# A change to a kernel

A Trainium2 kernel in raw Bass. Each change is traced through the code before it is run; then its result is given, and at the end why.

## The inputs

From the reference program:

~~~python
D_MODEL = 1024
BATCH = 1
SEQ = 512
DEPTH = 2
GRID_W = 64
CTX_LEN = 256
N_MIXERS = 3
N_MOD = 9
EPS = 1e-6
ROPE_BASE = 10000.0
D_FF = 128 * ((8 * D_MODEL + 3 * 128 - 1) // (3 * 128))
MLA_HEADS = D_MODEL // 128
MLA_NOPE = 128
MLA_ROPE = 64
MLA_V = 128
MLA_Q_RANK = 3 * D_MODEL // 8
MLA_KV_RANK = D_MODEL // 4
Q_BLOCK = 128
RET_HEADS = D_MODEL // 256
RET_DK = 256
RET_DV = 512
RET_CHUNK = 128
S5_GROUP = 16
S5_GROUPS = D_MODEL // S5_GROUP
S5_STATE = 64
S5_CHUNK = 128
DT_MIN = 1e-3
DT_MAX = 1e-1
N_MLA = (DEPTH + N_MIXERS - 1) // N_MIXERS
N_RET = (DEPTH + N_MIXERS - 2) // N_MIXERS
N_S5 = (DEPTH + N_MIXERS - 3) // N_MIXERS
kernel_name = 'hybrid_mla_retention_s5_dit'
~~~

The reference program's inputs, by name, type and shape:

~~~text
x: float32 [1, 512, 1024]
c: float32 [1, 1024]
ctx: float32 [1, 256, 1024]
c_ctx: float32 [1024]
ada_w: float32 [2, 1024, 9216]
ada_b: float32 [2, 9216]
norm_g: float32 [2, 3, 1024]
ffn_w_in: float32 [2, 2, 1024, 5632]
ffn_w_out: float32 [2, 2, 2816, 1024]
mla_w_in: float32 [1, 1024, 704]
mla_q_norm: float32 [1, 384]
mla_kv_norm: float32 [1, 256]
mla_w_uq: float32 [1, 384, 1536]
mla_w_ukv: float32 [1, 256, 2048]
mla_q_gain: float32 [1, 192]
mla_k_gain: float32 [1, 192]
mla_w_o: float32 [1, 1024, 1024]
ret_w_in: float32 [1, 1024, 6144]
ret_log1m_gamma: float32 [1, 2, 4]
ret_gn_gain: float32 [1, 2048]
ret_w_o: float32 [1, 2048, 1024]
s5_lam_re: float32 [0, 2, 64, 64]
s5_lam_im: float32 [0, 2, 64, 64]
s5_log_dt: float32 [0, 2, 64]
s5_b_re: float32 [0, 2, 64, 64, 16]
s5_b_im: float32 [0, 2, 64, 64, 16]
s5_c_re: float32 [0, 2, 64, 16, 64]
s5_c_im: float32 [0, 2, 64, 16, 64]
s5_d: float32 [0, 1024]
s5_glu_w: float32 [0, 1024, 2048]
s5_glu_b: float32 [0, 2048]
~~~

## The kernel

This version passes the check below. Parts that the changes do not touch are left out, as marked.

~~~python
from contextlib import ExitStack, contextmanager
import numpy as np
import concourse.bass as bass
from concourse import mybir
F32 = mybir.dt.float32
F32R = mybir.dt.float32r
ACT = mybir.ActivationFunctionType
ALU = mybir.AluOpType
AX_X = mybir.AxisListType.X
P = 128
D = 1024
KD = D // P
S, L = 512, 256
T = S + L
D_FF = P * ((8 * D + 3 * P - 1) // (3 * P))
BLOCKS = D_FF // (2 * P)
UNIT = 2048
N_MOD = 9
EPS = 1e-6
HEADS, NOPE, ROPE, DV = 8, 128, 64, 128
Q_RANK, KV_RANK = 384, 256
PAIRS = HEADS // 2
# ... lines 23 to 34 left out
Y_SETS = ((6, 7), (0, 2), (3, 5))
STREAMS = ((0, S), (S, L))
_cols = {}
_at = 0
for _name, _n in (("c", KD * 2), ("ada_b", 2 * N_MOD * KD), ("norm_g", 6 * KD * 2), ("q_norm", 3), ("kv_norm", 2),
                  ("qg_nope", 1), ("qg_rope", 1), ("kg_nope", 1), ("kg_rope", 1), ("gn", 16), ("log1m", 8)):
# ... lines 41 to 46 stand in the diff
        self.n, self.i, self.per = {}, None, {}
    def ahead(self, sem, n):
        k = self.n.get(sem.name, 0) + n
        if self.i is None or not self.per.get(sem.name):
            return k
        return self.i * self.per[sem.name] + k
    def next(self, sem, n=1):
        v = self.ahead(sem, n)
        self.n[sem.name] = self.n.get(sem.name, 0) + n
        return v
    @contextmanager
    def loop(self, eng, times, per):
        before = dict(self.n)
        self.per = {s.name: v for s, v in per.items()}
        with eng.Fori(0, times) as i:
            self.i = i
            yield i
        took = {k: v - before.get(k, 0) for k, v in self.n.items() if v != before.get(k, 0)}
        assert took == self.per, f"an iteration takes {took}"
        for k, v in took.items():
            self.n[k] = before.get(k, 0) + v * times
        self.i, self.per = None, {}
def build(nc, weights, ada, vecs, consts, x_in, rope_mla, rope_ret, dist_in, out):
    with ExitStack() as ctx:
        def sb(name, shape, dt=F32, where=ctx):
            return where.enter_context(nc.sbuf_tensor(name, shape, dt))
        def sem(name):
            return ctx.enter_context(nc.semaphore(name))
        ps = ctx.enter_context(nc.psum_tensor("ps", [P, 8, 512], F32))
        h = sb("h", [P, KD, T])
        xnh = sb("xnh", [P, KD, T], F32R)
        xnl = sb("xnl", [P, KD, T], F32R)
# ... lines 79 to 88 stand in the diff
        c_act = sb("c_act", [P, KD, 32])
        lg = sb("lg", [P, 5, 8])
        row = sb("row", [P, 3, 2])
        eps = sb("eps", [P, 1])
        def v(name):
# ... lines 94 to 96 left out
        hidh = sb("hidh", [P, 2, 2, T], F32R, ffn_mem)
# ... lines 98 to 102 left out
        ada_rows = sb("ada_rows", [P, ADA_PER, 256], F32, ffn_mem)
        ffn_mem.close()
        mla_mem = ExitStack()
        cqn = sb("cqn", [P, 2, 3, T], F32R, mla_mem)
        ckvn = sb("ckvn", [P, 2, 2, T], F32R, mla_mem)
        krr = sb("krr", [P, 2, T], F32R, mla_mem)
        qrr = sb("qrr", [P, 2, T], F32R, mla_mem)
        qn = sb("qn", [P, 2, 2, T], F32R, mla_mem)
        kn = sb("kn", [P, 2, 2, T], F32R, mla_mem)
# ... lines 112 to 117 stand in the diff
        rk = sb("rk", [P, 2, 2, T], F32R, ret_mem)
        rv = sb("rv", [P, 2, 6, 256], F32R, ret_mem)
        st = sb("st", [P, 2, 6, S], F32R, ret_mem)
        cr = sb("cr", [P, 2, S], F32, ret_mem)
        dist = sb("dist", [P, DIST_W], F32, ret_mem)
        dec = sb("dec", [P, 4, S], F32, ret_mem)
        rt = sb("rt", [P, 3, S], F32, ret_mem)
        rrs = sb("rrs", [P, S], F32, ret_mem)
# ... lines 126 to 133 left out
        loaded, x_loaded = sem("loaded"), sem("x_loaded")
        raw_full = [sem(f"raw_full{s}") for s in range(2)]
        w_hi = [sem(f"w_hi{s}") for s in range(2)]
        w_ready = [sem(f"w_ready{s}") for s in range(2)]
        ada_full = [sem(f"ada_full{s}") for s in range(2)]
        ada_used, ada_part, ada_row = sem("ada_used"), sem("ada_part"), sem("ada_row")
        ada_psum, ada_evac = sem("ada_psum"), sem("ada_evac")
        tab_full = sem("tab_full")
        dve_step = sem("dve_step")
        setup_done = sem("setup_done")
        sq_done, sq_added, ms_full, std_done = sem("sq_done"), sem("sq_added"), sem("ms_full"), sem("std_done")
        rms_ready, rms_full = sem("rms_ready"), sem("rms_full")
        prod_done, xn_hi, xn_ready = sem("prod_done"), sem("xn_hi"), sem("xn_ready")
        glu_full, silu_done, hid_done = sem("glu_full"), sem("silu_done"), sem("hid_done")
# ... lines 148 to 153 stand in the diff
        s_full, max_done, exp_done, p_done = sem("s_full"), sem("max_done"), sem("exp_done"), sem("p_done")
        pt_full, pt_hi, pt_ready = sem("pt_full"), sem("pt_hi"), sem("pt_ready")
        o_full, o_hi, o_ready = sem("o_full"), sem("o_hi"), sem("o_ready")
        lg_ready, lg_step = sem("lg_ready"), sem("lg_step")
        dec_exp, dec_done = sem("dec_exp"), sem("dec_done")
        qk_full, qk_val, qk_hi, qk_ready = sem("qk_full"), sem("qk_val"), sem("qk_hi"), sem("qk_ready")
        sc_full, sc_val, sc_hi, sc_ready = sem("sc_full"), sem("sc_val"), sem("sc_hi"), sem("sc_ready")
        osum_ready, mu_full, cen_done = sem("osum_ready"), sem("mu_full"), sem("cen_done")
        vsq_done, vsq_added, var_full, rstd_done = sem("vsq_done"), sem("vsq_added"), sem("var_full"), sem("rstd_done")
        g_full, g_silu, g_val, g_hi, g_ready = sem("g_full"), sem("g_silu"), sem("g_val"), sem("g_hi"), sem("g_ready")
        stored = sem("stored")
# ... lines 165 to 171 left out
        def _(sp):
            c = Count()
            sp.dma_start(vec[:], vecs).then_inc(loaded, 16)
            sp.dma_start(mats[:], consts).then_inc(loaded, 16)
# ... lines 176 to 178 left out
            with c.loop(sp, (N_UNITS - 2) // 2, {w_ready[0]: 1, w_ready[1]: 1}) as i:
                for s in range(2):
                    sp.wait_ge(w_ready[s], c.next(w_ready[s]))
                    sp.dma_start(raw[:, s, :], weights[bass.ds(i * 2 + (2 + s), 1)].rearrange("u p e -> (u p) e")
                                 ).then_inc(raw_full[s], 16)
            if N_UNITS % 2:
                sp.wait_ge(w_ready[0], c.next(w_ready[0]))
# ... lines 186 to 192 left out
        def _(pool):
# ... lines 194 to 208 left out
            pool.wait_ge(xn_ready, c.next(xn_ready, KD))
            pool.dma_start(cs[:], rope_mla).then_inc(tab_full, 16)
            pool.wait_ge(xn_ready, c.next(xn_ready, KD))
# ... lines 212 to 214 left out
            pool.wait_ge(xn_ready, c.next(xn_ready, 2 * KD))
# ... lines 216 to 218 left out
        def _(pe):
            c = Count()
            mm = nc.tensor.matmul
            def three(dst, lhs, rhs, first, last, rows=slice(0, P)):
                mm(dst, lhs[1][rows], rhs[0][rows], start=first, stop=False)
                mm(dst, lhs[0][rows], rhs[1][rows], start=False, stop=False)
                return mm(dst, lhs[0][rows], rhs[0][rows], start=False, stop=last)
            def w(s, a, n=P):
                return wh[:, s, a:a + n], wl[:, s, a:a + n]
            def xn(k, a, n):
                return xnh[:, k, a:a + n], xnl[:, k, a:a + n]
# ... lines 230 to 239 left out
            def ada_turn():
                pe.wait_ge(ada_row, c.next(ada_row))
                for u in range(ADA_PER):
                    for j in range(2):
                        at = 256 + 4 * u + 2 * j
                        ins = mm(ps[:, 4, at:at + 2], ada_rows[:, u, j * P:j * P + P], pick, start=True, stop=True)
                ins.then_inc(ada_psum, 1)
# ... lines 247 to 253 stand in the diff
                n, m = n_tok // 4, P // halves
                for i in range(halves):
                    for g in range(4):
                        col = 2 * g + i
                        for bank, t0, t1 in ((banks[0], 0, S), (banks[1], S, T)):
                            a, b = max(t0, g * n), min(t1, g * n + n)
                            if a < b:
                                ins = mm(ps[m * i:m * i + m, bank, a - t0:b - t0],
                                         quarter[:, col:col + 1].to_broadcast([P, m]), inv[:, a - g * n:b - g * n],
                                         start=True, stop=True)
                return ins
            def mean_square():
                pe.wait_ge(sq_added, c.next(sq_added, KD))
                quarter_sums(7, L, ssum, T).then_inc(ms_full, 1)
                pe.wait_ge(rms_ready, c.next(rms_ready))
                spread((6, 7), rms, T).then_inc(rms_full, 1)
            def ffn(n_streams, ada_halves, ada_first, slot, gate_units=0):
                streams = STREAMS[:n_streams]
                def up(j, s, first=False, wait_hid=True, y_left=0, wait_ada=False):
                    pe.wait_ge(w_ready[s], c.next(w_ready[s]))
# ... lines 274 to 279 left out
                    if first:
                        for k in range(KD):
                            pe.wait_ge(xn_ready, c.next(xn_ready))
# ... lines 283 to 293 left out
                def down(par, s, tail=False, ada_at=None):
                    pe.wait_ge(w_ready[s], c.next(w_ready[s]))
                    pe.wait_ge(hid_ready, c.next(hid_ready, 2))
                    for m in range(KD):
                        if m in (1, 2) and not tail:
                            pe.wait_ge(hid_done, c.ahead(hid_done, m))
# ... lines 300 to 305 left out
                        ins.then_inc(y_full, 1)
# ... lines 307 to 311 left out
                up(0, s0, first=True, wait_hid=False)
                up(1, s1, wait_hid=False)
                if ada_halves:
                    pe.wait_ge(hid_done, c.ahead(hid_done, 2))
# ... lines 316 to 346 left out
            pe.wait_ge(setup_done, c.next(setup_done))
            for g in range(0, ADA_FIRST - ADA_GATE, ADA_PER):
                ada_batch(g)
            mean_square()
            slot = ffn(2, 2, ADA_0, 0, ADA_GATE)
# ... lines 352 to 389 stand in the diff
            tiles = [(hh, q) for hh in range(2) for q in (4, 5, 0, 1, 2, 3)]
            def scores(n, hh, q):
                if n >= 2:
                    pe.wait_ge(exp_done, c.next(exp_done))
                b = 2 * (n % 2)
                qs = slice(q * P, q * P + P)
                for t0, n_key in (STREAMS if q < 4 else STREAMS[1:]):
                    bank = ps[:, b + (t0 > 0), 0:n_key]
                    ks = slice(t0, t0 + n_key)
# ... lines 399 to 402 left out
            def turn(n, hh, q):
# ... lines 404 to 406 left out
                for kc in (range(6) if q < 4 else (4, 5)):
                    ins = mm(ps[:, 4 + kc // 4, (kc % 4) * P:(kc % 4) * P + P], nrm[:, n % 2, kc * P:kc * P + P],
                             nrm[:, 2, (n % 2) * P:(n % 2) * P + P], start=True, stop=True)
                ins.then_inc(pt_full, 1)
            def weigh(hh, part):
                keys = (4, 5) if part == 2 else range(6)
                q0, bank, at = ((0, 6, 0), (L, 6, L), (L, 7, 0))[part]
                for kc in keys:
                    ins = three(ps[:, bank, at:at + L], (vv[0][:, kc, hh * DV:hh * DV + DV], vv[1][:, kc, hh * DV:hh * DV + DV]),
                                (pt[0][:, kc, q0:q0 + L], pt[1][:, kc, q0:q0 + L]), kc == keys[0], kc == keys[-1])
# ... lines 417 to 472 stand in the diff
                        weigh(hh, 0)
                    if q == 4 and hh == 1:
                        pe.wait_ge(pt_ready, c.ahead(pt_ready, 1))
                        weigh(0, 1)
# ... lines 477 to 483 left out
                for kk, s in enumerate((s0, s1)):
                    pe.wait_ge(w_ready[s], c.next(w_ready[s]))
                    for n_y in range(KD * kk, KD * kk + KD):
# ... lines 487 to 491 left out
                        ins.then_inc(y_full, 1)
# ... lines 493 to 500 left out
            def values(s, banks, first):
                pe.wait_ge(w_ready[s], c.next(w_ready[s]))
                for tc in range(6):
                    if tc == 4:
                        pe.wait_ge(v_ready, c.next(v_ready))
                    at = 256 * (tc % 2)
# ... lines 507 to 509 left out
                    if tc % 2:
                        ins.then_inc(v_full, 1)
                pe.wait_ge(v_ready, c.next(v_ready, 2))
# ... lines 513 to 519 left out
            with c.loop(pe, RET_HEADS, {w_ready[0]: 4, w_ready[1]: 4, v_ready: 6, qk_ready: 2, sc_ready: 6,
                                        osum_ready: 1, cen_done: 1, vsq_added: 4, rms_ready: 1, g_ready: 4, y_added: 16}):
                pe.wait_ge(w_ready[s0], c.next(w_ready[s0]))
                for k in range(KD):
                    pe.wait_ge(xn_ready, xn_before + k + 1)
# ... lines 525 to 527 left out
                pe.wait_ge(w_ready[s1], c.next(w_ready[s1]))
# ... lines 529 to 546 left out
                pe.wait_ge(w_ready[s0], c.next(w_ready[s0]))
                def gate(j, s, bank):
                    for k in range(KD):
                        ins = three(ps[:, bank, :], w(s, k * 256 + (j % 2) * P), xn(k, 0, S), k == 0, k == KD - 1)
# ... lines 551 to 557 stand in the diff
                pe.wait_ge(w_ready[s1], c.next(w_ready[s1]))
                pe.wait_ge(cen_done, c.next(cen_done))
                gate(2, s1, 4)
                pe.wait_ge(rms_ready, c.next(rms_ready))
                spread((1, None), rrs, S).then_inc(rms_full, 1)
                gate(3, s1, 5)
                for half, s in enumerate((s0, s1)):
                    pe.wait_ge(g_ready, c.next(g_ready, 2))
                    pe.wait_ge(w_ready[s], c.next(w_ready[s]))
                    for n_y in range(KD * half, KD * half + KD):
# ... lines 568 to 572 left out
                        ins.then_inc(y_full, 1)
# ... lines 574 to 578 left out
        def _(act):
            c = Count()
            fn = nc.scalar.activation
            def split_hi(s, n=UNIT):
                act.wait_ge(raw_full[s], c.next(raw_full[s], 16))
                fn(wh[:, s, 0:n], raw[:, s, 0:n], ACT.Copy).then_inc(w_hi[s], 1)
            def ada_copy():
                act.wait_ge(ada_used, c.next(ada_used, ADA_PER))
                fn(ada_rows[:].rearrange("p u e -> p (u e)"), ps[:, 1, :], ACT.Copy).then_inc(ada_row, 1)
            def squares(m, wait_h=True):
# ... lines 589 to 592 left out
                fn(act_buf[:, m % 2, :], h[:, m, :], ACT.Square).then_inc(sq_done, 1)
            def norm(layer, k, n_y=None):
# ... lines 595 to 601 left out
                fn(rms[:], ps[:, 7, L:L + T // 4], ACT.Sqrt, bias=eps[:, 0:1], scale=1.0 / D).then_inc(std_done, 1)
# ... lines 603 to 608 left out
            def ffn(n_streams, slot, ada_halves=0, gate_units=0, last=False):
                n_tok = (S, T)[n_streams - 1]
                def up(j, par, s, wait_buf=True, refill=True):
# ... lines 612 to 619 left out
                    fn(hidh[:, par, j, 0:n_tok], act_buf[:, j, 0:n_tok], ACT.Copy).then_inc(hid_hi, 1)
                    if refill:
                        split_hi(s)
                def down(s, refill=True, ada=False):
                    if ada:
                        ada_copy()
                    act.wait_ge(y_full, c.next(y_full, KD))
# ... lines 627 to 664 left out
            act.wait_ge(dve_step, c.next(dve_step, 2))
            fn(c_act[:, :, 0:2], v("c").rearrange("p (k j) -> p k j", j=2), ACT.Silu).then_inc(setup_done, 1)
            fn(lg[:, 0, :], v("log1m"), ACT.Exp).then_inc(lg_step, 1)
            act.wait_ge(lg_step, c.next(lg_step, 2))
            fn(lg[:, 2, :], lg[:, 1, :], ACT.Ln).then_inc(lg_step, 1)
# ... lines 670 to 672 left out
            split_hi(0)
            split_hi(1)
            act.wait_ge(x_loaded, 16)
            norm(0, 0, 0)
            slot = ffn(2, 0, 2, ADA_GATE)
            ada_copy()
# ... lines 679 to 723 stand in the diff
                act.wait_ge(max_done, c.next(max_done))
                b, e = n % 2, n % 2
                cols = (0, T) if q < 4 else (S, T)
                flat = ps[:, 2 * b:2 * b + 2, :].rearrange("p b t -> p (b t)")
                fn(nrm[:, e, cols[0]:cols[1]], flat[:, cols[0]:cols[1]], ACT.Exp, bias=row[:, 0, b:b + 1],
                   accum_out=row[:, 1, b:b + 1]).then_inc(exp_done, 1)
            def turned(n, hh, q):
                act.wait_ge(pt_full, c.next(pt_full))
                if q < 4:
                    fn(pt[0][:, 0:4, q * P:q * P + P], ps[:, 4, :].rearrange("p (k q) -> p k q", k=4), ACT.Copy)
                q0 = q * P if q < 4 else L + (q - 4) * P
                fn(pt[0][:, 4:6, q0:q0 + P], ps[:, 5, 0:256].rearrange("p (k q) -> p k q", k=2), ACT.Copy
                   ).then_inc(pt_hi, 1)
            def attended(hh, context):
                act.wait_ge(o_full, c.next(o_full))
# ... lines 739 to 770 stand in the diff
                        exponent(n + 1, *tiles[n + 1])
                    if q == 1:
                        attended(hh, 1)
# ... lines 774 to 779 stand in the diff
                    split_hi(s)
            norm(0, 2, 2 * KD * PAIRS)
            slot = ffn(2, slot, 2)
            norm(1, 0)
# ... lines 784 to 787 left out
            def part(wait, done, dst, src):
                act.wait_ge(wait, c.next(wait))
                fn(dst, src, ACT.Copy).then_inc(done, 1)
            with c.loop(act, RET_HEADS, {dec_done: 1, qk_full: 2, qk_val: 4, v_full: 6, sc_val: 6, o_full: 4, cen_done: 1,
# ... lines 792 to 796 left out
                fn(rt_flat[:, 0:640], rt_flat[:, 0:640], ACT.Exp).then_inc(dec_exp, 1)
# ... lines 798 to 804 left out
                fn(rk[:, 0, 1, S:T], ps[:, 5, 0:L], ACT.Copy).then_inc(qk_hi, 1)
# ... lines 806 to 818 left out
                for j in range(4):
                    if j >= 2:
                        act.wait_ge(vsq_added, c.next(vsq_added))
                    fn(rt[:, j % 2, :], dec[:, j, :], ACT.Square).then_inc(vsq_done, 1)
                c.next(vsq_added, 2)
                act.wait_ge(var_full, c.next(var_full))
                fn(rrs[:, 0:P], ps[:, 1, 0:P], ACT.Sqrt, bias=eps[:, 0:1], scale=1.0 / RET_DV).then_inc(rstd_done, 1)
                for j in range(4):
                    act.wait_ge(g_full, c.next(g_full))
                    fn(rt[:, 2, :], ps[:, 2 + j, :], ACT.Silu).then_inc(g_silu, 1)
# ... lines 829 to 831 left out
                for s in (s0, s1):
                    act.wait_ge(y_full, c.next(y_full, KD))
# ... lines 834 to 837 left out
        def _(dve):
            c = Count()
            tt, ts, stt = nc.vector.tensor_tensor, nc.vector.tensor_scalar, nc.vector.scalar_tensor_tensor
            def split_lo(s, n=UNIT):
                dve.wait_ge(w_hi[s], c.next(w_hi[s]))
                tt(wl[:, s, 0:n], raw[:, s, 0:n], wh[:, s, 0:n].bitcast(F32), ALU.subtract).then_inc(w_ready[s], 1)
            def step(ins):
                ins.then_inc(dve_step, 1)
                dve.wait_ge(dve_step, c.next(dve_step))
            def ada_out(chunk, n=ADA_PER):
                dve.wait_ge(ada_psum, c.next(ada_psum))
                b0 = _cols["ada_b"][0]
                at = slice(chunk, chunk + 2 * n) if isinstance(chunk, int) else bass.ds(chunk, 2 * n)
                bias = vec[:, b0:b0 + 2 * N_MOD * KD].rearrange("p (k j) -> p k j", j=1)[:, at, :]
# ... lines 852 to 855 left out
            def coefs(layer, k):
                g0 = _cols["norm_g"][0] + (layer * 3 + k) * 2 * KD
                gain = vec[:, g0:g0 + 2 * KD].rearrange("p (k j) -> p k j", j=2)
# ... lines 859 to 895 left out
            def add_y(m, n_streams, n_y=None):
                n_y = m if n_y is None else n_y
                dve.wait_ge(y_full, c.next(y_full))
                for i, (t0, n) in enumerate(STREAMS[:n_streams]):
                    bank = Y_SETS[n_y % 3][i]
# ... lines 901 to 903 left out
            def ffn(n_streams, slot, ada_halves=0, ada_first=0, gate_units=0, last=False):
# ... lines 905 to 932 left out
                if gate_units:
                    dve.wait_ge(ada_evac, c.ahead(ada_evac, gate_units // ADA_PER))
# ... lines 935 to 967 left out
            ts(lg[:, 1, :], lg[:, 0, :], -1.0, 1.0, ALU.mult, ALU.add).then_inc(lg_step, 1)
# ... lines 969 to 979 left out
            split_lo(0)
            split_lo(1)
            norm(0, 0, sums=True, gate=False)
            slot = ffn(2, 0, 2, ADA_0, ADA_GATE)
            ada_out(2 * (ADA_1 - ADA_PER))
            dve.wait_ge(ada_evac, c.next(ada_evac, ADA_GATE // ADA_PER + BLOCKS + 1))
            norm(0, 1)
# ... lines 987 to 999 stand in the diff
                tt(dst, src, hi_part.bitcast(F32), ALU.subtract).then_inc(item_ready, 1)
            def rotated(i):
                dve.wait_ge(item_swapped, c.next(item_swapped))
# ... lines 1003 to 1027 stand in the diff
                dve.wait_ge(s_full, c.next(s_full))
                b = n % 2
                cols = (0, T) if q < 4 else (S, T)
                flat = ps[:, 2 * b:2 * b + 2, :].rearrange("p b t -> p (b t)")
                nc.vector.tensor_reduce(row[:, 0, b:b + 1], flat[:, cols[0]:cols[1]], AX_X, ALU.max, negate=True
                                        ).then_inc(max_done, 1)
            def diagonal(n, hh, q):
# ... lines 1035 to 1037 left out
                ts(nrm[:, 2, b * P:b * P + P], ident, row[:, 2, b:b + 1], None, ALU.mult).then_inc(p_done, 1)
            def turned(n, hh, q):
                dve.wait_ge(pt_hi, c.next(pt_hi))
# ... lines 1041 to 1043 left out
                q0 = q * P if q < 4 else L + (q - 4) * P
                tt(pt[1][:, 4:6, q0:q0 + P], ps[:, 5, 0:256].rearrange("p (k q) -> p k q", k=2),
                   pt[0][:, 4:6, q0:q0 + P].bitcast(F32), ALU.subtract).then_inc(pt_ready, 1)
            def attended(hh, context):
                dve.wait_ge(o_hi, c.next(o_hi))
                t0, n = STREAMS[context]
                tt(oo[1][:, hh, t0:t0 + n], ps[:, 6 + context, 0:n], oo[0][:, hh, t0:t0 + n].bitcast(F32),
# ... lines 1051 to 1083 stand in the diff
                        maximum(n + 1, *tiles[n + 1])
                    if q == 1:
                        attended(hh, 1)
# ... lines 1087 to 1092 stand in the diff
                    if n_y == KD + 1:
                        split_lo(s0)
                split_lo(s1)
            norm(0, 2, sums=True)
            slot = ffn(2, slot, 2, ADA_1)
# ... lines 1098 to 1107 left out
            with c.loop(dve, RET_HEADS, {dec_exp: 1, qk_full: 2, qk_hi: 5, v_hi: 6, qk_ready: 2, sc_ready: 6, sc_full: 6, sc_hi: 6, o_full: 4,
# ... lines 1109 to 1115 left out
                ts(rt_flat[:, 0:640], dist[:, 256:DIST_W], -float(S), nlgb, ALU.add, ALU.mult).then_inc(dec_done, 1)
# ... lines 1117 to 1144 left out
                def value(t, bank):
                    dve.wait_ge(v_hi, c.next(v_hi))
                    tt(rv[:, 1, 2 * t:2 * t + 2, :], two_tiles(bank), rv[:, 0, 2 * t:2 * t + 2, :].bitcast(F32),
                       ALU.subtract).then_inc(v_ready, 1)
# ... lines 1149 to 1179 left out
                for j in range(4):
# ... lines 1181 to 1183 left out
                    else:
                        dve.wait_ge(vsq_added, c.next(vsq_added))
                        tt(rrs[:], rrs[:], rt[:, j % 2, :], ALU.add).then_inc(vsq_added, 1)
                c.next(vsq_added)
                dve.wait_ge(rstd_done, c.next(rstd_done))
                nc.vector.reciprocal(rrs[:, 0:P], rrs[:, 0:P]).then_inc(rms_ready, 1)
                dve.wait_ge(rms_full, c.next(rms_full))
                for j in range(4):
# ... lines 1192 to 1194 left out
                    tt(dec[:, j, :], dec[:, j, :], rt[:, 2, :], ALU.mult).then_inc(g_val, 1)
# ... lines 1196 to 1224 left out
def _mla_units(w_in, w_uq, w_ukv, w_o):
    w_in = np.concatenate([w_in, w_in[:, Q_RANK + KV_RANK:]], 1)
# ... lines 1227 to 1236 left out
def _ret_units(w_in, w_o):
    hdk, hdv = RET_HEADS * RET_DK, RET_HEADS * RET_DV
    u = _chunks(w_in, 256)
    q, k, val, gate = u[:4], u[4:8], u[8:16], u[16:24]
    o = _rows(w_o, 2)
    order = []
    for n in range(RET_HEADS):
        order += [q[n], k[n], val[2 * n], val[2 * n + 1], gate[2 * n], gate[2 * n + 1], o[2 * n], o[2 * n + 1]]
    return order
def _angles(pos, dim):
# ... lines 1247 to 1262 stand in the diff
    sign = np.where((np.arange(64) & 16) == 0, -1.0, 1.0).astype(np.float32)[:, None]
    rope = np.stack([np.cos(ang), np.sin(ang) * sign], 1)
    rope = np.concatenate([rope, rope], 0).astype(np.float32)
    ang = _angles(pos, RET_DK).T
    ret = np.stack([np.cos(ang), np.sin(ang)], 1).astype(np.float32)
    dist = (np.arange(DIST_W)[None, :] - 384 - np.arange(P)[:, None]).astype(np.float32)
    return mats, rope, ret, dist
def kernel(**inputs):
# ... lines 1271 to 1286 left out
        return np.repeat(col(x), 2, axis=1)
# ... lines 1288 to 1295 left out
    mats, rope, ret, dist = _tables()
# ... lines 1297 to 1305 left out
~~~

## The check

Each version is built for the chip and then run in the instruction-level simulator with its race detector on. The run must end, and the outputs must be finite and agree with the reference within bounds. A version can fail by a data race, a semaphore race, a deadlock, NaN or inf, wrong values, a read of memory that it has not written, or a refusal by the build. The simulator fills memory that was never written with NaN and refuses most reads of bytes that still belong to an earlier tile.

## Change 1, to the kernel above

~~~diff
--- before.py
+++ after.py
@@ -41,6 +41,7 @@
     _cols[_name] = (_at, _at + _n)
     _at += _n
 N_VEC = _at
+N_MATS = 2 * P + 74
 DIST_W = 896
 class Count:
     def __init__(self):
@@ -79,10 +80,11 @@
         raw = sb("raw", [P, 2, UNIT])
         wh = sb("wh", [P, 2, UNIT], F32R)
         wl = sb("wl", [P, 2, UNIT], F32R)
-        mats = sb("mats", [P, 4 * P + 10])
-        ones, ones64, swap, ident = (mats[:, i * P:i * P + P] for i in range(4))
-        pick = mats[:, 4 * P:4 * P + 2]
-        quarter = mats[:, 4 * P + 2:4 * P + 10]
+        mats = sb("mats", [P, N_MATS])
+        swap, ident = mats[:, 0:P], mats[:, P:2 * P]
+        ones, ones64 = mats[:, 2 * P:2 * P + 32], mats[:, 2 * P + 32:2 * P + 64]
+        pick = mats[:, 2 * P + 64:2 * P + 66]
+        quarter = mats[:, 2 * P + 66:N_MATS]
         vec = sb("vec", [P, N_VEC])
         mods = sb("mods", [P, 2 * N_MOD * KD, 2])
         coef = sb("coef", [P, 2, KD, 2])
@@ -112,6 +114,7 @@
         cs = sb("cs", [P, 2, S], F32, mla_mem)
         sqb = sb("sqb", [P, T], F32, mla_mem)
         nrm = sb("nrm", [P, 3, T], F32, mla_mem)
+        irms = sb("irms", [P, T // 4], F32, mla_mem)
         mla_mem.close()
         ret_mem = ExitStack()
         rq = sb("rq", [P, 2, 2, S], F32R, ret_mem)
@@ -148,6 +151,7 @@
         hid_hi, hid_ready = sem("hid_hi"), sem("hid_ready")
         y_full, y_added = sem("y_full"), sem("y_added")
         item_full, item_sq, item_ms, item_std = sem("item_full"), sem("item_sq"), sem("item_ms"), sem("item_std")
+        item_inv, item_rms = sem("item_inv"), sem("item_rms")
         item_v, item_swapped, item_rot = sem("item_v"), sem("item_swapped"), sem("item_rot")
         item_hi, item_ready = sem("item_hi"), sem("item_ready")
         v_full, v_hi, v_ready = sem("v_full"), sem("v_hi"), sem("v_ready")
@@ -247,7 +251,7 @@
             def quarter_sums(bank, at, sq, n_tok, first=True, last=True, mat=ones):
                 n = n_tok // 4
                 for g in range(4):
-                    ins = mm(ps[32 * g:32 * g + 32, bank, at:at + n], mat[:, 48:80], sq[:, g * n:g * n + n],
+                    ins = mm(ps[32 * g:32 * g + 32, bank, at:at + n], mat, sq[:, g * n:g * n + n],
                              start=first, stop=last)
                 return ins
             def spread(banks, inv, n_tok, halves=1):
@@ -352,38 +356,47 @@
             ada_batch(ADA_1 - ADA_PER)
             mean_square()
             sets = ((0, 1), (2, 3), (4, 5))
-            def project(n_item, lhs, rhs, ks, s=None, first=False):
-                if n_item >= 3:
-                    pe.wait_ge(item_v, c.next(item_v))
+            def project(n_item, lhs, rhs, ks):
                 for i, (t0, n) in enumerate(STREAMS):
                     for k in range(ks):
-                        if first and i == 0:
-                            pe.wait_ge(xn_ready, c.next(xn_ready))
                         ins = three(ps[:, sets[n_item % 3][i], 0:n], lhs(k), rhs(k, t0, n), k == 0, k == ks - 1)
                 ins.then_inc(item_full, 1)
+            def item_sum(bank, at=L, first=True, last=True, mat=ones):
+                pe.wait_ge(item_sq, c.next(item_sq))
+                quarter_sums(bank, at, sqb, T, first, last, mat).then_inc(item_ms, 1)
+            def item_spread(halves=1):
+                pe.wait_ge(item_inv, c.next(item_inv))
+                spread((6, 7), irms[:], T, halves).then_inc(item_rms, 1)
             def w_in(s, j):
                 return lambda k: w(s, k * 256 + j * P)
             s0, s1 = slot, 1 - slot
             pe.wait_ge(w_ready[s0], c.next(w_ready[s0]))
-            for n_item in range(6):
-                s = (s0, s1, s0)[n_item // 2]
-                if n_item in (2, 4):
-                    pe.wait_ge(w_ready[s], c.next(w_ready[s]))
-                project(n_item, w_in(s, n_item % 2), xn, KD, first=(n_item == 0))
-                if n_item in (0, 1, 2):
-                    pe.wait_ge(item_sq, c.next(item_sq))
-                    mm(ps[:, 6, :], ones, sqb[:, 0:S], start=(n_item == 0), stop=(n_item == 2))
-                    mm(ps[:, 7, 0:L], ones, sqb[:, S:T], start=(n_item == 0), stop=(n_item == 2)).then_inc(item_ms, 1)
-                if n_item in (3, 4, 5):
-                    pe.wait_ge(item_sq, c.next(item_sq))
-                    if n_item in (3, 5):
-                        pe.wait_ge(item_std, c.next(item_std))
-                    mat = ones64 if n_item == 5 else ones
-                    mm(ps[:, 6, :], mat, sqb[:, 0:S], start=(n_item != 4), stop=(n_item != 3))
-                    mm(ps[:, 7, 0:L], mat, sqb[:, S:T], start=(n_item != 4), stop=(n_item != 3)).then_inc(item_ms, 1)
-            pe.wait_ge(item_std, c.ahead(item_std, 1))
+            for k in range(KD):
+                pe.wait_ge(xn_ready, c.next(xn_ready))
+                for n_item in range(2):
+                    for i, (t0, n) in enumerate(STREAMS):
+                        ins = three(ps[:, sets[n_item][i], 0:n], w_in(s0, n_item)(k), xn(k, t0, n), k == 0, k == KD - 1)
+                    if k == KD - 1:
+                        ins.then_inc(item_full, 1)
+            item_sum(6, 0, True, False)
+            pe.wait_ge(w_ready[s1], c.next(w_ready[s1]))
+            project(2, w_in(s1, 0), xn, KD)
+            item_sum(6, 0, False, False)
+            item_sum(6, 0, False, True)
+            item_spread()
+            project(3, w_in(s1, 1), xn, KD)
+            pe.wait_ge(w_ready[s0], c.next(w_ready[s0]))
+            project(4, w_in(s0, 0), xn, KD)
+            item_sum(3, L, True, False)
+            project(5, w_in(s0, 1), xn, KD)
+            item_sum(3, L, False, True)
             pe.wait_ge(item_v, c.next(item_v, 3))
-            mm(ps[:, 6, :], swap, nrm[:, 2, 0:S], start=True, stop=True).then_inc(item_swapped, 1)
+            item_spread()
+            item_sum(5)
+            pe.wait_ge(item_v, c.next(item_v, 2))
+            item_spread()
+            pe.wait_ge(item_v, c.next(item_v))
+            mm(ps[:, 6, :], swap, nrm[:, 0, 0:S], start=True, stop=True).then_inc(item_swapped, 1)
             pe.wait_ge(item_ready, c.next(item_ready, 6))
             c.next(item_rot)
             slot = s1
@@ -417,56 +430,55 @@
                 if part:
                     ins.then_inc(o_full, 1)
             s0, s1 = slot, 1 - slot
-            with c.loop(pe, PAIRS, {w_ready[0]: 2, w_ready[1]: 2, item_v: 5, item_sq: 5, item_std: 5,
+            with c.loop(pe, PAIRS, {w_ready[0]: 2, w_ready[1]: 2, item_v: 5, item_sq: 5, item_inv: 5,
                                     item_ready: 5, item_rot: 1, v_ready: 3, exp_done: 12, p_done: 12, pt_ready: 12, o_ready: 4,
                                     y_added: 16}):
                 pe.wait_ge(w_ready[s0], c.next(w_ready[s0]))
                 cq = lambda k, t0, n: (cqn[:, 0, k, t0:t0 + n], cqn[:, 1, k, t0:t0 + n])
                 ckv = lambda k, t0, n: (ckvn[:, 0, k, t0:t0 + n], ckvn[:, 1, k, t0:t0 + n])
-                def head_sum(mat):
-                    pe.wait_ge(item_std, c.next(item_std))
-                    pe.wait_ge(item_sq, c.next(item_sq))
-                    mm(ps[:, 6, :], mat, sqb[:, 0:S], start=True, stop=True)
-                    mm(ps[:, 7, 0:L], mat, sqb[:, S:T], start=True, stop=True).then_inc(item_ms, 1)
                 project(0, lambda k: w(s0, k * 384 + 256), cq, 3)
                 project(1, lambda k: w(s0, k * 384), cq, 3)
-                head_sum(ones64)
+                item_sum(1, mat=ones64)
                 project(2, lambda k: w(s0, k * 384 + 128), cq, 3)
-                pe.wait_ge(item_std, c.ahead(item_std, 1))
+                item_spread(halves=2)
+                item_sum(3)
+                pe.wait_ge(w_ready[s1], c.next(w_ready[s1]))
                 pe.wait_ge(item_v, c.next(item_v))
                 mm(ps[:, 6, :], swap, nrm[:, 0, 0:S], start=True, stop=True).then_inc(item_swapped, 1)
+                project(3, lambda k: w(s1, k * 512), ckv, 2)
                 pe.wait_ge(item_rot, c.next(item_rot))
-                head_sum(ones)
-                pe.wait_ge(w_ready[s1], c.next(w_ready[s1]))
-                for i, (t0, n) in enumerate(STREAMS):
-                    for k in range(2):
-                        ins = three(ps[:, sets[0][i], 0:n], w(s1, k * 512), ckv(k, t0, n), k == 0, k == 1)
-                ins.then_inc(item_full, 1)
-                head_sum(ones)
+                item_spread()
+                item_sum(5)
+                project(4, lambda k: w(s1, k * 512 + P), ckv, 2)
                 pe.wait_ge(item_v, c.next(item_v))
-                for i, (t0, n) in enumerate(STREAMS):
-                    for k in range(2):
-                        ins = three(ps[:, sets[1][i], 0:n], w(s1, k * 512 + P), ckv(k, t0, n), k == 0, k == 1)
-                ins.then_inc(item_full, 1)
-                head_sum(ones)
+                item_spread()
+                item_sum(1)
+                def value(t):
+                    for tc in (2 * t, 2 * t + 1):
+                        at = 256 * (tc % 2)
+                        for k in range(2):
+                            ins = three(ps[:, 4 + t % 2, at:at + 256], ckv(k, tc * P, P), w(s1, k * 512 + 256, 256),
+                                        k == 0, k == 1)
+                    ins.then_inc(v_full, 1)
+                value(0)
                 pe.wait_ge(item_v, c.next(item_v))
-                for tc in range(6):
-                    if tc == 4:
-                        head_sum(ones)
-                        pe.wait_ge(v_ready, c.next(v_ready))
-                    at = 256 * (tc % 2)
-                    for k in range(2):
-                        ins = three(ps[:, 4 + tc // 2 % 2, at:at + 256], ckv(k, tc * P, P), w(s1, k * 512 + 256, 256),
-                                    k == 0, k == 1)
-                    if tc % 2:
-                        ins.then_inc(v_full, 1)
-                c.next(item_v, 2)
-                pe.wait_ge(item_ready, c.next(item_ready, 5))
-                pe.wait_ge(v_ready, c.next(v_ready, 2))
+                item_spread()
+                item_sum(3)
+                value(1)
+                pe.wait_ge(v_ready, c.next(v_ready))
+                value(2)
+                pe.wait_ge(item_v, c.next(item_v))
+                item_spread()
+                pe.wait_ge(item_ready, c.next(item_ready, 4))
                 scores(0, *tiles[0])
                 for n, (hh, q) in enumerate(tiles):
+                    if n == 5:
+                        pe.wait_ge(item_ready, c.next(item_ready))
                     if n + 1 < len(tiles):
                         scores(n + 1, *tiles[n + 1])
+                    if n == 0:
+                        pe.wait_ge(v_ready, c.next(v_ready, 2))
+                        pe.wait_ge(item_v, c.next(item_v))
                     if q == 1:
                         weigh(hh, 2)
                     if q == 3:
@@ -551,7 +563,7 @@
                     ins.then_inc(g_full, 1)
                 gate(0, s0, 2)
                 pe.wait_ge(osum_ready, c.next(osum_ready))
-                mm(ps[:, 0, :], ones, rrs[:], start=True, stop=True).then_inc(mu_full, 1)
+                mm(ps[:, 0, :], ones[:, 0:1].to_broadcast([P, P]), rrs[:], start=True, stop=True).then_inc(mu_full, 1)
                 gate(1, s0, 3)
                 pe.wait_ge(vsq_added, c.next(vsq_added, 4))
                 quarter_sums(1, 0, rrs, S).then_inc(var_full, 1)
@@ -679,45 +691,47 @@
             norm(0, 1)
             s0, s1 = slot, 1 - slot
             sets = ((0, 1), (2, 3), (4, 5))
-            def square(n_item, wait_sq=True):
+            def square(n_item, row, n_ready=0):
                 act.wait_ge(item_full, c.next(item_full))
-                if wait_sq:
+                if n_ready:
+                    act.wait_ge(item_ready, c.next(item_ready, n_ready))
+                fn(nrm[:, row, 0:S], ps[:, sets[n_item % 3][0], :], ACT.Copy)
+                fn(nrm[:, row, S:T], ps[:, sets[n_item % 3][1], 0:L], ACT.Copy)
+                if c.n.get(item_ms.name):
                     act.wait_ge(item_ms, c.ahead(item_ms, 0))
                 fn(sqb[:, 0:S], ps[:, sets[n_item % 3][0], :], ACT.Square)
                 fn(sqb[:, S:T], ps[:, sets[n_item % 3][1], 0:L], ACT.Square).then_inc(item_sq, 1)
-            def root(i, dim, n_ms=1):
+            def root(dim, bank, at=L, n_ms=1):
                 act.wait_ge(item_ms, c.next(item_ms, n_ms))
-                fn(nrm[:, i, 0:S], ps[:, 6, :], ACT.Sqrt, bias=eps[:, 0:1], scale=1.0 / dim)
-                fn(nrm[:, i, S:T], ps[:, 7, 0:L], ACT.Sqrt, bias=eps[:, 0:1], scale=1.0 / dim).then_inc(item_std, 1)
-            def hi(dst, src, wait=item_v, rot=False):
+                fn(irms[:], ps[:, bank, at:at + T // 4], ACT.Sqrt, bias=eps[:, 0:1], scale=1.0 / dim
+                   ).then_inc(item_std, 1)
+            def hi(dst, src, wait=item_v):
                 act.wait_ge(wait, c.next(wait))
                 fn(dst, src, ACT.Copy).then_inc(item_hi, 1)
-            square(0, False)
+            square(0, 1)
             c.next(item_ms)
-            act.wait_ge(item_ms, c.ahead(item_ms, 0))
-            square(1, False)
+            square(1, 2)
             split_hi(s0)
             c.next(item_ms)
-            act.wait_ge(item_ms, c.ahead(item_ms, 0))
-            square(2, False)
-            root(0, Q_RANK)
+            square(2, 0)
+            root(Q_RANK, 6, 0)
             for k in range(3):
                 hi(cqn[:, 0, k, :], nrm[:, (1, 2, 0)[k], :])
                 if k == 0:
-                    square(3, False)
+                    square(3, 1, 1)
                     split_hi(s1)
                 if k == 1:
                     c.next(item_ms)
-                    act.wait_ge(item_ms, c.ahead(item_ms, 0))
-                    square(4, False)
-            root(1, KV_RANK)
-            hi(ckvn[:, 0, 0, :], nrm[:, 2, :])
-            square(5, False)
+                    square(4, 2, 1)
+            root(KV_RANK, 3)
+            square(5, 0, 1)
             split_hi(s0)
-            hi(ckvn[:, 0, 1, :], nrm[:, 1, :])
-            root(2, ROPE)
+            hi(ckvn[:, 0, 0, :], nrm[:, 1, :])
+            hi(ckvn[:, 0, 1, :], nrm[:, 2, :])
+            root(2 * ROPE, 5)
             c.next(item_v)
-            hi(krr[:, 0, :], nrm[:, 2, :], item_rot)
+            hi(krr[:, 0, :], nrm[:, 0, :], item_rot)
+            act.wait_ge(item_ready, c.next(item_ready, 3))
             slot = s1
             tiles = [(hh, q) for hh in range(2) for q in (4, 5, 0, 1, 2, 3)]
             def exponent(n, hh, q):
@@ -739,32 +753,32 @@
                 t0, n = STREAMS[context]
                 fn(oo[0][:, hh, t0:t0 + n], ps[:, 6 + context, 0:n], ACT.Copy).then_inc(o_hi, 1)
             s0, s1 = slot, 1 - slot
-            with c.loop(act, PAIRS, {item_full: 5, item_ms: 5, item_v: 5, item_rot: 1, v_full: 3, max_done: 12,
+            with c.loop(act, PAIRS, {item_full: 5, item_ms: 5, item_v: 5, item_ready: 5, item_rot: 1, v_full: 3, max_done: 12,
                                      pt_full: 12, o_full: 4, y_full: 16, raw_full[0]: 32, raw_full[1]: 32}):
-                square(0)
-                root(0, ROPE)
-                square(1, False)
+                square(0, 0)
+                root(ROPE, 1)
+                square(1, 1)
+                root(NOPE, 3)
+                square(2, 2)
+                split_hi(s0, 1024)
                 c.next(item_v)
                 hi(qrr[:, 0, :], nrm[:, 0, :], item_rot)
-                root(1, NOPE)
-                square(2, False)
-                split_hi(s0, 1024)
+                root(NOPE, 5)
                 hi(qn[:, 0, 0, :], nrm[:, 1, :])
-                root(2, NOPE)
-                square(3, False)
+                square(3, 0, 1)
+                root(NOPE, 1)
                 hi(qn[:, 0, 1, :], nrm[:, 2, :])
-                root(0, NOPE)
-                square(4, False)
-                hi(kn[:, 0, 0, :], nrm[:, 0, :])
+                square(4, 1, 1)
                 def value(t):
                     act.wait_ge(v_full, c.next(v_full))
                     fn(vv[0][:, 2 * t:2 * t + 2, :], two_tiles(4 + t % 2), ACT.Copy).then_inc(v_hi, 1)
                 value(0)
+                root(NOPE, 3)
                 value(1)
-                root(1, NOPE)
+                hi(kn[:, 0, 0, :], nrm[:, 0, :])
+                value(2)
                 hi(kn[:, 0, 1, :], nrm[:, 1, :])
-                value(2)
-                split_hi(s1, 1024)
+                c.next(item_ready, 3)
                 exponent(0, *tiles[0])
                 for n, (hh, q) in enumerate(tiles):
                     if n + 1 < len(tiles):
@@ -774,6 +788,8 @@
                     if q == 4 and hh == 1:
                         attended(0, 0)
                     turned(n, hh, q)
+                    if n == 1:
+                        split_hi(s1, 1024)
                 attended(1, 0)
                 for s in (s0, s1):
                     act.wait_ge(y_full, c.next(y_full, KD))
@@ -987,13 +1003,15 @@
             s0, s1 = slot, 1 - slot
             sets = ((0, 1), (2, 3), (4, 5))
             gate_cols = {n: v(n) for n in ("q_norm", "kv_norm", "qg_nope", "qg_rope", "kg_nope", "kg_rope")}
-            def inverse(i):
+            def inverse():
                 dve.wait_ge(item_std, c.next(item_std))
-                step(nc.vector.reciprocal(nrm[:, i, :], nrm[:, i, :]))
-            def scaled(n_item, i_rms, i_out, gain):
+                nc.vector.reciprocal(irms[:], irms[:]).then_inc(item_inv, 1)
+            def scaled(row, gain, spread=True):
+                if spread:
+                    dve.wait_ge(item_rms, c.next(item_rms))
                 for i, (t0, n) in enumerate(STREAMS):
-                    ins = stt(out=nrm[:, i_out, t0:t0 + n], in0=ps[:, sets[n_item % 3][i], 0:n], scalar=gain,
-                              in1=nrm[:, i_rms, t0:t0 + n], op0=ALU.mult, op1=ALU.mult)
+                    ins = stt(out=nrm[:, row, t0:t0 + n], in0=nrm[:, row, t0:t0 + n], scalar=gain,
+                              in1=ps[:, 6 + i, 0:n], op0=ALU.mult, op1=ALU.mult)
                 ins.then_inc(item_v, 1)
             def lo(dst, hi_part, src):
                 dve.wait_ge(item_hi, c.next(item_hi))
@@ -1003,25 +1021,26 @@
                 tt(nrm[:, i, 0:S], nrm[:, i, 0:S], cs[:, 0, :], ALU.mult)
                 step(tt(ps[:, 6, :], ps[:, 6, :], cs[:, 1, :], ALU.mult))
                 tt(nrm[:, i, 0:S], nrm[:, i, 0:S], ps[:, 6, :], ALU.add).then_inc(item_rot, 1)
-            inverse(0)
+            split_lo(s0)
+            inverse()
             g = gate_cols["q_norm"]
             for k, i_out in enumerate((1, 2, 0)):
-                scaled(k, 0, i_out, g[:, k:k + 1])
-                lo(cqn[:, 1, k, :], cqn[:, 0, k, :], nrm[:, i_out, :])
-                if k == 1:
-                    split_lo(s0)
+                scaled(i_out, g[:, k:k + 1], k == 0)
+                if k:
+                    lo(cqn[:, 1, k - 1, :], cqn[:, 0, k - 1, :], nrm[:, k, :])
             split_lo(s1)
-            inverse(1)
+            lo(cqn[:, 1, 2, :], cqn[:, 0, 2, :], nrm[:, 0, :])
+            inverse()
             g = gate_cols["kv_norm"]
-            for k, i_out in enumerate((2, 1)):
-                scaled(3 + k, 1, i_out, g[:, k:k + 1])
+            for k, i_out in enumerate((1, 2)):
+                scaled(i_out, g[:, k:k + 1], k == 0)
                 lo(ckvn[:, 1, k, :], ckvn[:, 0, k, :], nrm[:, i_out, :])
             split_lo(s0)
-            inverse(2)
-            scaled(5, 2, 2, gate_cols["kg_rope"])
+            inverse()
+            scaled(0, gate_cols["kg_rope"])
             dve.wait_ge(tab_full, 16)
-            rotated(2)
-            lo(krr[:, 1, :], krr[:, 0, :], nrm[:, 2, :])
+            rotated(0)
+            lo(krr[:, 1, :], krr[:, 0, :], nrm[:, 0, :])
             slot = s1
             tiles = [(hh, q) for hh in range(2) for q in (4, 5, 0, 1, 2, 3)]
             def maximum(n, hh, q):
@@ -1051,33 +1070,33 @@
                    ALU.subtract).then_inc(o_ready, 1)
             s0, s1 = slot, 1 - slot
             with c.loop(dve, PAIRS, {item_std: 5, item_hi: 5, item_swapped: 1, v_hi: 3, s_full: 12, exp_done: 12,
-                                     pt_hi: 12, o_hi: 4, y_full: 16, w_hi[0]: 2, w_hi[1]: 2, dve_step: 5 + 1 + 12}):
-                inverse(0)
-                scaled(0, 0, 0, gate_cols["qg_rope"])
+                                     pt_hi: 12, o_hi: 4, y_full: 16, w_hi[0]: 2, w_hi[1]: 2, item_rms: 5,
+                                     dve_step: 1 + 12}):
+                inverse()
+                scaled(0, gate_cols["qg_rope"])
+                inverse()
                 rotated(0)
                 lo(qrr[:, 1, :], qrr[:, 0, :], nrm[:, 0, :])
-                inverse(1)
-                scaled(1, 1, 1, gate_cols["qg_nope"])
+                scaled(1, gate_cols["qg_nope"])
+                inverse()
                 lo(qn[:, 1, 0, :], qn[:, 0, 0, :], nrm[:, 1, :])
-                inverse(2)
-                scaled(2, 2, 2, gate_cols["qg_nope"])
-                split_lo(s0, 1024)
+                scaled(2, gate_cols["qg_nope"])
+                inverse()
                 lo(qn[:, 1, 1, :], qn[:, 0, 1, :], nrm[:, 2, :])
-                inverse(0)
-                scaled(3, 0, 0, gate_cols["kg_nope"])
-                lo(kn[:, 1, 0, :], kn[:, 0, 0, :], nrm[:, 0, :])
                 def value(t):
                     dve.wait_ge(v_hi, c.next(v_hi))
                     tt(vv[1][:, 2 * t:2 * t + 2, :], two_tiles(4 + t % 2), vv[0][:, 2 * t:2 * t + 2, :].bitcast(F32),
                        ALU.subtract).then_inc(v_ready, 1)
                 value(0)
+                scaled(0, gate_cols["kg_nope"])
+                inverse()
                 value(1)
-                inverse(1)
-                scaled(4, 1, 1, gate_cols["kg_nope"])
+                lo(kn[:, 1, 0, :], kn[:, 0, 0, :], nrm[:, 0, :])
+                split_lo(s0, 1024)
+                scaled(1, gate_cols["kg_nope"])
+                value(2)
+                maximum(0, *tiles[0])
                 lo(kn[:, 1, 1, :], kn[:, 0, 1, :], nrm[:, 1, :])
-                value(2)
-                split_lo(s1, 1024)
-                maximum(0, *tiles[0])
                 for n, (hh, q) in enumerate(tiles):
                     diagonal(n, hh, q)
                     if n + 1 < len(tiles):
@@ -1087,6 +1106,8 @@
                     if q == 4 and hh == 1:
                         attended(0, 0)
                     turned(n, hh, q)
+                    if n == 1:
+                        split_lo(s1, 1024)
                 attended(1, 0)
                 for n_y in range(2 * KD):
                     add_y(n_y % KD, 2, n_y)
@@ -1247,16 +1268,16 @@
     inv = (np.float32(10000.0) ** (-np.arange(0, dim, 2, dtype=np.float32) / np.float32(dim))).astype(np.float32)
     return pos.astype(np.float32)[:, None] * inv[None, :]
 def _tables():
-    mats = np.zeros((P, 4 * P + 10), np.float32)
-    mats[:, 0:P] = 1.0
-    mats[:64, P:P + 64] = mats[64:, P + 64:2 * P] = 1.0
+    mats = np.zeros((P, N_MATS), np.float32)
+    mats[:, 2 * P:2 * P + 32] = 1.0
+    mats[:64, 2 * P + 32:2 * P + 48] = mats[64:, 2 * P + 48:2 * P + 64] = 1.0
     for p in range(P):
-        mats[p ^ 16, 2 * P + p] = 1.0
-        mats[p, 3 * P + p] = 1.0
+        mats[p ^ 16, p] = 1.0
+        mats[p, P + p] = 1.0
         if p % 32 < 2:
-            mats[p, 4 * P + p % 32] = 1.0
+            mats[p, 2 * P + 64 + p % 32] = 1.0
         if p % 16 == 0:
-            mats[p, 4 * P + 2 + p // 16] = 1.0
+            mats[p, 2 * P + 66 + p // 16] = 1.0
     pos = np.arange(S)
     a_row, a_col = _angles(pos // 64, 32), _angles(pos % 64, 32)
     ang = np.concatenate([a_row, a_row, a_col, a_col], 1).T
~~~

### Trace

1. Hunks in order.
   - N_MATS = 330. `ones` and `ones64` shrink to 32 columns, and `swap`, `ident`, `pick` and `quarter` move.
   - New `irms` [P,192] and new semaphores item_inv and item_rms.
   - `quarter_sums` takes `mat` whole.
   - PE prologue: items 0 and 1 interleaved by k. Sums go to bank 6 at 0, then bank 3 at 256, then bank 5 at 256. Spreads go to banks 6 and 7.
   - PE pair loop: sums in banks 1, 3, 5, 1, 3; values in banks 4 and 5.
   - Retention mean uses a broadcast column.
   - ACT: `square` copies PSUM to nrm before squaring; `root` writes irms; split_hi(s1) moves to n == 1.
   - DVE: `inverse` on irms, `scaled` from nrm times banks 6/7, reordered splits.
   - `_tables` follows the layout.

2. Tables. The code gives swap 0:128, ident 128:256, ones 256:288, ones64 288:320, pick 320:322, quarter 322:330. `_tables` writes `p ^ 16, p`, `P + p`, `2 * P + 64 + p % 32` and `2 * P + 66 + p // 16`, which agree. ones64 gives half 0 in columns 0:16 and half 1 in 16:32, so group g leaves its sums on partitions 32g+0..15 and 32g+16..31. `spread` with halves=2 picks column 2g+i, which is row 32g+16i. With halves=1 it picks row 32g. The values are right. mats shrinks by 768 bytes and irms adds 768, so space is no question.

3. Operands. `scaled` has one PSUM input (`ps[:, 6 + i, 0:n]`) and one SBUF input, within the Trainium skill's PSUM rule that a VectorE instruction may take at most one tensor from PSUM. The mean's broadcast stationary has the form `spread` already uses.

4. Prologue waits of ACT on item_ms. square(0) skips the wait because the count is unset. square(1) waits for 1, square(2) for 2, root for 3, square(3) for 3, square(4) for 4, root for 5, square(5) for 5, root for 6. PE issues six item_sum calls, so sqb is never rewritten under a reader. item_ready is taken as 1, 2, 3, then 3 more: 6, matching three cqn, two ckvn and one krr.

5. Is irms rewritten while `spread` reads it? The second root needs item_ms 5, raised by a matmul issued after the first item_spread. The TensorE page states that matmuls complete in program order, so the reads are over. The third root needs item_ms 6, after the second spread. Closed by `item_sum(5)` standing behind `item_spread()`.

6. Do the projections reuse banks safely without the old item_v wait? project(3) writes banks 0 and 1 after item_sq 1, carried by square(0)'s last ACT read. project(4) writes 2 and 3 after item_sq 2; project(5) writes 4 and 5 after item_sq 3. DVE no longer reads those banks. Spread 2 overwrites 6 and 7 behind item_v 3; spread 3 behind item_v 5; the swap behind item_v 6.

7. Weight slots: split_hi(s0) follows square(1), hence item_full 2. split_hi(s1) follows square(3), item_full 4. The next split_hi(s0) follows square(5), item_full 6. Each slot's readers have ended.

8. Where does each sum share a bank with live data? Bank 6 at 0 carries only sums for items 0 to 2. item_sum(5) waits for item_sq 6, when item 5's bank is read out. The pair item_sum(3, L, True, False) and item_sum(3, L, False, True) differs. PE runs:
   `project(4, w_in(s0, 0), xn, KD)`
   `item_sum(3, L, True, False)`
   Item 4 % 3 = 1, so project(4) fills bank 2 and bank 3 columns 0:256, then raises item_full to 5. The sum that follows waits only for item_sq 4, which square(3), on item 3 in banks 0 and 1, raises. It writes bank 3 columns 256:448 on all four quadrants.

9. What does ACT do with bank 3 then? square(4, 2, 1) waits for item_full 5 and item_ready 2, and at once runs `fn(nrm[:, row, S:T], ps[:, sets[n_item % 3][1], 0:L], ACT.Copy)`, a read of bank 3. The wait on item_ms 4, which the sum raises, comes after that copy and covers only the two Squares. Does item_ready 2 order the copy? It comes from DVE's lo for cqn slice 1, which depends on hi(k=1) and item_v, and on nothing PE does after spread 1. So the copy follows project(4) but is unordered with the sum's four matmuls.

10. Can they meet in time? item_sq 4 needs item 3 squared, which can be over while project(4) runs its long KD loop, project(4) having also waited for w_ready[s0]. Then item_full 5 releases ACT as PE enters the four 192-column sums directly. ACT first copies 512 columns of bank 2, then bank 3. Where ACT is late, a ready state for an overlap may not occur, but no wait forbids it. The columns are disjoint; the PSUM page says a TensorE write and a ScalarE read of one bank and quadrant collide even at disjoint columns. The second sum into bank 3 waits for item_sq 5 and is ordered.

11. Pair loop, the same question. Sum 1 waits for item_sq 1 and uses item 0's bank 1. Sum 2 uses item 1's bank 3 after item_sq 2. Sum 3 uses bank 5 after item_sq 3. project(3) enters bank 1 after item_inv 1, so root's read is done; project(4) enters bank 3 after item_inv 2. Sums 4 and 5 use banks 1 and 3 after item_sq 4 and 5. value(0) and value(1) enter banks 4 and 5 after item_inv 3. Each sum sits in its own item's bank, which the prologue's first bank-3 sum does not.

12. Loop counts. PE item_v is 1+1+1+1+1 = 5; item_inv 5; item_sq 5; item_ready 4+1; v_ready 1+2. ACT item_ready is 1+1+3, and item_v 1+4. DVE item_rms 5 and dve_step 1 from `rotated`. They fit the dictionaries.

13. Loop cycles and rows. DVE's second inverse precedes `rotated`; it needs root(NOPE, 3), fed by PE's item_sum(3), issued before the swap's wait, so no cycle. square(3) rewrites row 0 after qrr's lo (item_ready 1), square(4) row 1 after qn 0's lo (2). exponent(1) rewrites row 1 only after maximum(1), which stands behind lo for kn 1. scores(6) is issued at n == 5 behind the fifth item_ready. These close.

14. Weighing. Values, counts and deadlocks close. One fault remains: the first bank-3 sum against ACT's copy of item 4, with no semaphore between them. It comes in the prologue, before the loop. The doubt is whether the check judges by bank or by bytes, since the bytes are disjoint, and whether the two overlap in the simulated schedule. The forecast is a data race in the form of a PSUM bank conflict on bank 3.

Verdict before the run: it fails with a data race (chance of passing: 24 in 100).

### Result

The version failed with a data race.

~~~text
PsumBankConflict: PSUM bank conflict (core 0): Activation READ(ps) and the earlier PE WRITE(ps) both use PSUM bank 3, partitions 0-31, and nothing orders them: the earlier instruction is PE instruction #3804 and engine Activation is only synchronized with PE instructions through #3803.
Prior Instruction I-1688 :  PE Matmult wait:S[item_sq]>=4 out=[dt.float32@ps_set+1792:[[4096, 32], [1, 192]]] in=[dt.float32@sqb_set:[[768, 128], [1, 192]], dt.float32@mats_set+256:[[330, 128], [1, 32]]] start_tensor_calc=True stop_tensor_calc=False tile_size=(128, 32) tile_position=(0, 0) 
Current Instruction I-6250 : ACT Activation out=[dt.float32@nrm_set+2048:[[2304, 128], [1, 256]]] in=[dt.float32@ps_set+1536:[[4096, 128], [1, 256]], 0, 1, 0] func=ActivationFunctionType.Copy 
~~~

## Trying a fix

Steps 8 to 10 found it: PE #3804 writes `ps_set+1792`, bank 3 column 256, after `item_sq` 4; Activation reads item 4 at `ps_set+1536`, ordered only through #3803. The sum needs a bank already read out: item 3's bank 1, idle until the pair loop.

~~~diff
--- before.py
+++ after.py
@@ -388,7 +388,7 @@
             pe.wait_ge(w_ready[s0], c.next(w_ready[s0]))
             project(4, w_in(s0, 0), xn, KD)
-            item_sum(3, L, True, False)
+            item_sum(1, L, True, False)
             project(5, w_in(s0, 1), xn, KD)
-            item_sum(3, L, False, True)
+            item_sum(1, L, False, True)
             pe.wait_ge(item_v, c.next(item_v, 3))
             item_spread()
@@ -724,5 +724,5 @@
                     c.next(item_ms)
                     square(4, 2, 1)
-            root(KV_RANK, 3)
+            root(KV_RANK, 1)
             square(5, 0, 1)
             split_hi(s0)
~~~

`item_sq` 4 covers both of item 3's reads of bank 1, and `project(4)` and `project(5)` use banks 2 to 5, so the two partial sums still accumulate undisturbed. The loop's `project(0)` reaches bank 1 only after `item_inv` closed the root's read. No count or space changes. The remaining risk is a fault later in the pair loop or in left-out lines, which the early stop hid. Chance of passing: 82 in 100.

The patched version passed the check.

The run confirms that the two partial sums accumulate in bank 1 and that the check finds no other fault; nothing was run on a chip. The patch cures the fault: item 3's reads of bank 1 end before `item_sq` 4, and `root` reads the sum there. It adds no wait and keeps the change's overlap, giving up only bank 3 for this sum.

## Why change 1 failed

PSUM conflicts go by bank and quadrant, so a sum in spare columns must be ordered with every read of the item beside it. In change 1, item 4's copies stand ahead of the wait for item_ms 4, which the sum raises, so that wait protects only the Squares.

In the kernel before change 1 the sums went to banks 6 and 7, apart from items in banks 0 to 5.

If the two overlapped, a chip would raise a collision error and the copy could read wrong data: the PSUM page measured TensorE writes against ScalarE reads colliding even at disjoint columns. That timing was not run.

The trace in hindsight. Steps 8 and 9 decided it, and step 10 drew the conclusion that the run bears out.

Step 9 has one false phrase: item_ready 2 depends "on nothing PE does after spread 1". ACT issues `hi` for k == 1 after `square(3, 1, 1)`, which waits for item_full 4, raised by project(3), and PE issues that after the first `item_spread()`. The conclusion stands, since project(3) precedes the sum.

The result settles the doubt of step 14: this check judges by bank and by missing order, not by bytes. The counts of steps 4, 11 and 12 recount as written, and the patched version leaves them unchanged.

To carry over. When a change puts a reduction's result in spare columns of a PSUM bank, check that every access of another engine to the same bank and quadrant, including reads newly placed ahead of an old wait, is ordered with the write, because PSUM conflicts go by bank and quadrant.
